# A change to a kernel

A Trainium2 kernel in Tile. Each change is traced through the code before it is run; then its result is given, and at the end why.

## The inputs

From the reference program:

~~~python
D_MODEL = 1024
BATCH = 1
SEQ = 256
DEPTH = 2
N_META = 16
CONV_GROUPS = 8
CONV_GROUP_DIM = 64
D_CONV = CONV_GROUPS * CONV_GROUP_DIM
CONV_WIDTH = 3
MLA_HEADS = 8
QK_NOPE = 64
QK_ROPE = 32
V_HEAD = 64
Q_LORA = 256
KV_LORA = 128
D_MLA = MLA_HEADS * V_HEAD
ROPE_BASE = 10000.0
Q_BLOCK = 128
NEG_INF = -1e30
D_FF = 2816
N_BRANCH = 2
ALPHA = (2 * DEPTH) ** 0.25
BETA = (8 * DEPTH) ** -0.25
LN_EPS = 1e-5
RMS_EPS = 1e-6
IN_SPLITS = (D_CONV, D_CONV, D_CONV, Q_LORA, KV_LORA, QK_ROPE, D_MODEL, D_MODEL)
D_IN = sum(IN_SPLITS)
CHUNK = 64
N_BRANCH_2 = 3
POOL_GROUPS = 4
POOL_GW = 128
POOL_W = POOL_GROUPS * POOL_GW
POOL_WINDOWS = (2, 4, 8, 16)
ML_HEADS = 4
ML_DH = 128
ML_W = ML_HEADS * ML_DH
CONV_W = 4
FOX_HEADS = 8
FOX_DH = 64
FOX_W = FOX_HEADS * FOX_DH
N_EXPERTS = 8
TOP_K = 2
D_FF_EXPERT = 3584
MOE_BLOCK = 128
NORM_EPS = 1e-6
IN_SIZES = (POOL_W, ML_W, ML_W, ML_W, ML_W, ML_HEADS, ML_HEADS, FOX_W, FOX_W, FOX_W, FOX_HEADS, N_BRANCH_2 * D_MODEL)
def setup_inputs(seed=0):
    out = dict(first_inputs(seed))
    for name, value in second_inputs(seed + 1).items():
        if name != "x":
            out[name + "_2"] = value
    return out
def setup_inputs(seed=0):
    import zlib
    import numpy as np
    out = dict(_drawn_inputs(seed))
    spreads = {}
    factors = {'mix_b_gate': 8.0,
     'q_norm_g': 8.0,
     'kv_norm_g': 6.786,
     'ml_b_i_2': 64.0,
     'moe_b_router_2': 3.671}
    for name, (base, spread) in spreads.items():
        noise = np.random.default_rng([zlib.crc32(name.encode()), seed]).standard_normal(out[name].shape)
        drawn = base * np.exp(spread * noise) if base else spread * noise
        out[name] = __import__('jax').numpy.asarray(drawn.astype(out[name].dtype))
    for name, factor in factors.items():
        out[name] = (out[name] * factor).astype(out[name].dtype)
    return out
~~~

## The kernel

This version passes the check below. Parts that the changes do not touch are left out, as marked.

~~~python
from contextlib import ExitStack
import numpy as np
import concourse.bass as bass
import concourse.tile as tile
from concourse import mybir
from concourse._compat import with_exitstack
F32 = mybir.dt.float32
F32R = mybir.dt.float32r
BF16 = mybir.dt.bfloat16
U32 = mybir.dt.uint32
I32 = mybir.dt.int32
AF = mybir.ActivationFunctionType
OP = mybir.AluOpType
AX = mybir.AxisListType
D = 1024
SEQ = 256
META = 16
TF = SEQ + META
TA = TF + 2
L = 2
KD = D // 128
D_FF = 2816
MF = D_FF // 128
ALPHA = (2 * L) ** 0.25
LN_EPS = 1e-5
RMS_EPS = 1e-6
HEADS = 8
MLA_SCALE = 96 ** -0.5
FOX_SCALE = 64 ** -0.5
ML_SCALE = 128 ** -0.5
NEG = -1e30
N_EXP = 8
FIRST = 3
FE = 3584
NFE = FE // 512
MFE = FE // 128
EARLY = (5, 12, 20, 27, 35, 44, 54, 64)
POOL_WINDOWS = (2, 4, 8, 16)
P_LNG, P_LNB, P_BG, P_CW, P_QN, P_KN = 0, 24, 48, 64, 76, 78
P1 = 79
Q_MIX, Q_PS, Q_CW, Q_MN, Q_FFN, Q_B16 = 0, 8, 12, 44, 48, 56
P2 = 72
P2_0 = L * P1
P_FIN = P2_0 + L * P2
P_BR = P_FIN + 8
NPV = P_BR + 8
C_ID, C_TRI, C_STR, C_ROPE, C_RC, C_IOTA, C_I8, C_RK = 0, 128, 256, 384, 656, 720, 976, 984
NCV = 1256
@with_exitstack
def model(ctx, tc, a, out, stop=None):
    nc = tc.nc
    def pool(name, bufs, space=None):
        kw = {} if space is None else {"space": space}
        return ctx.enter_context(tc.tile_pool(name=name, bufs=bufs, **kw))
    cpool = pool("const", 1)
    wpool = pool("wts", 1)
    hpool = pool("hid", 1)
    ps = pool("ps", 4, bass.MemoryType.PSUM)
    cst = cpool.tile([128, NCV], F32, name="cst")
    pv = cpool.tile([128, NPV], F32, name="pv")
    ones = cpool.tile([128, 128], F32, name="ones")
    onesd = cpool.tile([128, 128], F32, name="onesd")
    identb = cpool.tile([128, 128], BF16, name="identb")
    mqkb = cpool.tile([128, 128], BF16, name="mqkb")
    mstb = cpool.tile([128, 128], BF16, name="mstb")
    selb = cpool.tile([96, 8], BF16, name="selb")
# ... lines 67 to 69 left out
    h = hpool.tile([128, KD, TF], F32, tag="h", name="h0")
    cnt = [0]
    def nm(s):
        cnt[0] += 1
        return f"{s}{cnt[0]}"
    def par(c, rows=slice(0, 128)):
        return pv[rows, c:c + 1]
    def psum(tag="mm"):
        return ps.tile([128, 512], F32, tag=tag, name=nm(tag), bufs={"mm": 3, "at": 3, "ov": 2}[tag])
    TMP = {"t": 6, "fx": 4, "cv": 4, "cw": 2, "sg": 2, "d": 2, "pp": 3}
    BASE = ("t", "fx", "sq", "aq", "ax", "r", "mr", "wgb")
    phase = [None]
    def tmp(n=TF, dt=F32, tag="t", bufs=None):
        bufs = TMP[tag] if bufs is None else bufs
        return (tpool if tag in BASE else phase[0]).tile([128, n], dt, tag=tag, name=nm(tag), bufs=bufs)
    def split(dh, dl, src):
        nc.scalar.copy(dh, src)
        nc.vector.tensor_sub(dl, src, dh.bitcast(F32))
    def parts_of(raw):
        w = tuple(wpool.tile([128, 1024], F32R, tag=t, name=nm(t), bufs=5)[:, :raw.shape[1]] for t in ("wh", "wl"))
        with ExitStack() as st:
            if behind and behind[0] > 0:
                behind[0] -= 1
            elif behind:
                for i in behind[1:]:
                    st.enter_context(tc.issue_after(i))
                behind.clear()
            split(w[0], w[1], raw)
        return w
    behind = []
    raws = [wpool] * 3
    def load_parts(src):
        n = 1
        for d in src.shape[1:]:
            n *= d
        raws.append(raws.pop(0))
        raw = raws[-1].tile([128, 2048], F32, tag="raw", name=nm("raw"), bufs=raws.count(raws[-1]))
        dst = raw[:, :n]
        if len(src.shape) == 3:
            dst = dst.rearrange("p (a b) -> p a b", b=src.shape[2])
        nc.sync.dma_start(dst, src)
        return [parts_of(raw[:, c:min(c + 1024, n)]) for c in range(0, n, 1024)]
    class Stream:
        def __init__(self, src, early={}):
            self.src, self.at, self.parts, self.early = src, -1, None, early
        def slot(self, i):
            if i // 2 != self.at:
                self.at = i // 2
                e = self.early.get(self.at)
                self.parts = load_parts(self.src[self.at]) if e is None else [parts_of(t) for t in e]
            return self.parts[i % 2]
        def tile(self, i):
            c = slice(i % 8 * 128, i % 8 * 128 + 128)
            return tuple(w[:, c] for w in self.slot(i // 8))
    def linear(o, ws, i, x, nk):
        for k in range(nk):
            mm3(o, ws.tile(i + k), x(k), k == 0, k == nk - 1)
        return o
    def mm3(o, w, x, start, stop):
        nc.tensor.matmul(o, w[0], x[0], start=start, stop=False)
        nc.tensor.matmul(o, w[0], x[1], start=False, stop=False)
        nc.tensor.matmul(o, w[1], x[0], start=False, stop=stop)
    def mm3r(o, x, w, start, stop):
        nc.tensor.matmul(o, x[0], w[0], start=start, stop=False)
        nc.tensor.matmul(o, x[1], w[0], start=False, stop=False)
        nc.tensor.matmul(o, x[0], w[1], start=False, stop=stop)
    def fmm(o, lhsT, rhs, start=True, stop=True):
        nc.tensor.matmul(o, lhsT, rhs, start=start, stop=stop)
    sctx = ctx.enter_context(ExitStack())
    gpool = pool("parts", 1)
    spool = pool("s4", 12)
    tpool = sctx.enter_context(tc.tile_pool(name="tmp", bufs=1))
    def hl_tiles():
        return tuple(gpool.tile([128, KD, TA], F32R, tag=t, name=nm(t)) for t in ("hh", "hl"))
    class Hidden:
        def __init__(self, norm, c0, g=None, b=None, eps=None, tokens=False):
            self.norm, self.c0, self.g, self.b, self.eps, self.tokens = norm, c0, g, b, eps, tokens
            self.n = TF - c0
            self.i = 0
        def begin(self):
            self.hh, self.hl = hl_tiles()
            if self.norm == "ln":
                for j, c in enumerate((self.g, self.b)):
                    col, dh = pv[:, c:c + KD, None], self.hh[:, :, TF + j:TF + j + 1]
                    nc.vector.tensor_copy(dh, col)
                    nc.vector.tensor_sub(self.hl[:, :, TF + j:TF + j + 1], col, dh.bitcast(F32))
        def x(self, c0=None):
            e = TA if self.norm == "ln" else TF
            c0 = self.c0 if c0 is None else c0
            return lambda k: (self.hh[:, k, c0:e], self.hl[:, k, c0:e])
        def cols(self, c0=None):
            return (TA if self.norm == "ln" else TF) - (self.c0 if c0 is None else c0)
        def add(self, x):
            n, i, c0 = self.n, self.i, self.c0
            if i == 0:
                self.begin()
            dh, dl = self.hh[:, i, c0:TF], self.hl[:, i, c0:TF]
            self.i += 1
            if self.norm is None:
                split(dh, dl, x)
                return
            g = par(self.g + i)
            self.last = nc.scalar.activation(dh, x, AF.Copy, scale=g).ins
            nc.vector.scalar_tensor_tensor(dl, x, g, dh.bitcast(F32), op0=OP.mult, op1=OP.subtract)
            mean = self.norm == "ln"
            q = tmp(tag="sq", bufs=2)[:, :n]
            nc.scalar.activation(q, x, AF.Square)
            if i == 0:
                self.aq, self.ax = q, x
            elif i < KD - 1:
                for a, b in (("aq", q), ("ax", x)):
                    if a == "aq" or mean:
                        o = tmp(tag=a, bufs=1)[:, :n] if i == 1 else getattr(self, a)
                        nc.gpsimd.tensor_add(o, getattr(self, a), b)
                        setattr(self, a, o)
            if i == KD - 1 and self.tokens:
                o = psum("ov")
                for b in range(2):
                    ts = slice(128 * b, 128 * b + 128)
                    fmm(o[:, b:b + 1], self.aq[:, ts], onesd[:, :1], True, False)
                    fmm(o[:, b:b + 1], q[:, ts], onesd[:, :1], False, True)
                self.r = gpool.tile([128, 2], F32, tag="rt", name=nm("rt"), bufs=2)
                inv_sqrt(self.r, o[:, :2], self.eps)
                return
            if self.tokens:
                return
            if i == KD - 2:
                self.s2 = psum("ov")[:, :n]
                fmm(self.s2, onesd, self.aq, True, False)
                if mean:
                    self.s1 = psum("ov")[:, :n]
                    fmm(self.s1, onesd, self.ax, True, False)
            if i == KD - 1:
                if mean:
                    fmm(self.s1, onesd, x, False, True)
                fmm(self.s2, onesd, q, False, True)
                self.scales()
        def scales(self):
# ... lines 208 to 210 left out
            rn = r[:, c0:]
            v = self.s2
            if self.norm == "ln":
                self.mr = tmp(tag="mr", bufs=1)
                mn = self.mr[:, c0:]
                m2 = tmp()[:, :n]
                nc.scalar.activation(m2, self.s1, AF.Square)
                v = tmp()[:, :n]
                nc.vector.tensor_sub(v, self.s2, m2)
            self.done = inv_sqrt(rn, v, self.eps)
            if self.norm == "ln":
                nc.vector.scalar_tensor_tensor(mn, self.s1, -1.0, rn, op0=OP.mult, op1=OP.mult)
        def fix(self, o, c0=None):
            c0 = self.c0 if c0 is None else c0
            n = TF - c0
            if self.norm is None:
                return o[:, :n], None
            t = tmp(tag="fx")[:, :n]
            nc.vector.tensor_mul(t, o[:, :n], self.r[:, c0:])
            if self.norm == "rms":
                return t, None
            w = tpool.tile([128, 2], F32, tag="wgb", name=nm("wgb"), bufs=6)
            nc.vector.tensor_copy(w, o[:, n:n + 2])
            nc.vector.scalar_tensor_tensor(t, self.mr[:, c0:], w[:, 0:1], t, op0=OP.mult, op1=OP.add)
            return t, w[:, 1:2]
        def finish(self, parts=None, nxt=None):
            c0 = self.c0
            for k in range(KD):
                x = h[:, k, c0:]
                nc.vector.tensor_mul(x, x, self.r[:, c0:])
                nc.vector.tensor_add(x, x, self.mr[:, c0:])
                with ExitStack() as st:
                    if nxt is not None and k:
                        st.enter_context(tc.issue_after(nxt.last))
                    nc.scalar.activation(x, x, AF.Identity, scale=par(self.g + k), bias=par(self.b + k))
                if parts is not None:
                    split(parts[0][k // 4][:, k % 4, :self.n], parts[1][k // 4][:, k % 4, :self.n], x)
                if nxt is not None:
                    nxt.add(x)
            if nxt is not None:
                behind[:] = [5] + nxt.done
        def by_token(self):
            o = psum("at")
            for b in range(2):
                nc.tensor.transpose(o[:, b:b + 1], self.r[0:1, META + 128 * b:META + 128 * b + 128], ident[0:1, 0:1])
            t = gpool.tile([128, 2], F32, tag="rt", name=nm("rt"), bufs=2)
            nc.vector.tensor_copy(t, o[:, :2])
            return t
    def inv_sqrt(dst, v, eps, scale=1.0, t=None):
        t = tmp()[:, :dst.shape[1]] if t is None else t
        nc.vector.tensor_scalar(t, v, scale, eps, op0=OP.mult, op1=OP.add)
        nc.scalar.activation(dst, t, AF.Ln)
        e = nc.scalar.activation(dst, dst, AF.Exp, scale=-0.5)
        nc.vector.tensor_mul(t, t, dst)
        nc.vector.scalar_tensor_tensor(t, t, -0.5, dst, op0=OP.mult, op1=OP.mult)
        v = nc.vector.scalar_tensor_tensor(dst, t, 1.5, dst, op0=OP.add, op1=OP.mult)
        return [e.ins, v.ins]
    def log_exp_table():
        tc.keep_in_program_order(nc.scalar.preload_act_table_set("natural_log_exp_and_others"))
    def s4(dt=F32, tag="s4", bufs=None):
        return spool.tile([128, 4, TF], dt, tag=tag, name=nm(tag), bufs=bufs)
    def residual(m, o, nxt, scale):
        hm = h[:, m, nxt.c0:]
        if scale == 1.0:
            nc.vector.tensor_add(hm, o, hm)
        else:
            nc.vector.scalar_tensor_tensor(hm, hm, scale, o, op0=OP.mult, op1=OP.add)
        nxt.add(hm)
    def parts(t, n):
        return lambda k: (t[0][k // 4][:, k % 4, :n], t[1][k // 4][:, k % 4, :n])
    def ffn(hid, up_src, down_src, nxt, scale, early={}, hook=None):
        c0 = hid.c0
        n = TF - c0
        ln = hid.norm == "ln"
        x, w, fix = hid.x(), hid.cols(), hid.fix
        if ln:
            normed = tuple([s4(F32R, tag=t, bufs=2) for _ in range(2)] for t in ("m", "rg"))
            hid.finish(normed)
        ah, al = [], []
        ws = Stream(up_src, early)
        for m in range(MF):
            if m == 3 and hook is not None:
                hook()
            if m == FIRST and ln:
                x, w, fix = parts(normed, n), n, lambda o: (o, None)
            if m % 4 == 0:
                ah.append(s4(F32R))
                al.append(s4(F32R))
            g, u = (linear(psum(t)[:, :w], ws, 16 * m + 8 * j, x, KD) for j, t in enumerate(("mm", "at")))
            g, gb = fix(g)
            s = tmp()[:, :n]
            nc.scalar.activation(s, g, AF.Silu, bias=0.0 if gb is None else gb)
            ub = None
            if hid.norm != "rms":
                u, ub = fix(u)
            act = tmp()[:, :n]
            if ub is None:
                nc.vector.tensor_mul(act, u, s)
            else:
                nc.vector.scalar_tensor_tensor(act, u, ub, s, op0=OP.add, op1=OP.mult)
            split(ah[-1][:, m % 4, :n], al[-1][:, m % 4, :n], act)
        log_exp_table()
        ws = Stream(down_src)
        for m in range(KD):
            o = linear(psum()[:, :n], ws, MF * m, parts((ah, al), n), MF)
            if hid.norm == "rms":
                o, _ = fix(o)
            residual(m, o, nxt, scale)
    def sigmoid(dst, src, nbias=None):
        nc.scalar.activation(dst, src, AF.Exp, scale=-1.0, bias=0.0 if nbias is None else nbias)
        nc.vector.tensor_scalar(dst, dst, 1e18, 1.0, op0=OP.min, op1=OP.add)
        nc.scalar.activation(dst, dst, AF.Ln)
        nc.scalar.activation(dst, dst, AF.Exp, scale=-1.0)
        return dst
# ... lines 325 to 362 left out
        for i, (s, sh) in enumerate(srcs):
# ... lines 364 to 374 left out
    def mixer1(l, hid, nxt):
        c0, cq0 = hid.c0, nxt.c0
        n = TF - cq0
        pb = l * P1
        wi = Stream(a["w_in1"][l])
        at = [0]
        def chunk(cs):
            i = at[0]
            at[0] += KD
            return hid.fix(linear(psum()[:, :hid.cols(cs)], wi, i, hid.x(cs), KD), cs)
# ... lines 385 to 387 left out
        krs, sh = chunk(0)
        krs2 = tmp()
        nc.scalar.activation(krs2, krs, AF.Identity, bias=sh)
# ... lines 391 to 440 left out
        for hd in range(HEADS):
            o = psum()[:, :n]
            for k in range(2):
                mm3(o, wuq.tile(2 * hd + k), (cq[:, k, :n], cq[:, 2 + k, :n]), k == 0, k == 1)
# ... lines 445 to 450 left out
        def scores(s, hd, q0, nk):
            nq = nk - q0
            q, k = qT[hd // 4][:, hd % 4], kT[hd // 4][:, hd % 4]
            fmm(s, q[:, q0:nk], k[:, :nk], True, False)
            fmm(s[:, q0:], identb[:nq, :nq], mqkb[:nq, :nq], False, True)
        attention(qtiles, cq0, scores, lambda b, kn, hd: vt[b][:kn, hd * 64:hd * 64 + 64], ym)
        for j in range(2, 4):
            conv(j)
        hid.finish()
        def gate(dst, i):
            t, sh = chunk(cq0)
            nb = tmp(1, tag="nb", bufs=4)
            nc.vector.scalar_tensor_tensor(nb, sh, -1.0, par(pb + P_BG + i), op0=OP.mult, op1=OP.subtract)
            return sigmoid(dst, t, nb)
        mt = [s4(tag="m", bufs=2) for _ in range(2)]
        rt = [s4(tag="rg", bufs=2) for _ in range(2)]
        wb = Stream(a["w_brc"][l])
        for j in range(KD):
            e = gate(tmp(tag="sg")[:, :n], j)
            o = linear(psum()[:, :n], wb, 4 * j, parts(([yc[0]], [yc[1]]), n), 4)
            nc.vector.tensor_mul(mt[j // 4][:, j % 4, :n], o, e)
        for j in range(KD):
            gate(rt[j // 4][:, j % 4, :n], 8 + j)
        mh = [s4(F32R), s4(F32R)]
        ml = [s4(F32R), s4(F32R)]
        wb = Stream(a["w_brm"][l])
        for j in range(KD):
            r = rt[j // 4][:, j % 4, :n]
            o = linear(psum()[:, :n], wb, 4 * j, parts(([ym[0]], [ym[1]]), n), 4)
            nc.vector.tensor_mul(r, o, r)
            nc.vector.tensor_add(r, r, mt[j // 4][:, j % 4, :n])
            split(mh[j // 4][:, j % 4, :n], ml[j // 4][:, j % 4, :n], r)
        wo = Stream(a["w_o"][l])
        for j in range(KD):
            residual(j, linear(psum()[:, :n], wo, KD * j, parts((mh, ml), n), KD), nxt, ALPHA)
    def mixer2(l, hid, nxt, ahead=None):
        n, c0 = SEQ, META
        pb = P2_0 + l * P2
        wi = Stream(a["w_in2"][l])
        at = [0]
        hh, hl = hid.hh, hid.hl
        rt_ = hid.by_token()
        def chunk():
            i = at[0]
            at[0] += KD
            return linear(psum()[:, :n], wi, i, hid.x(), KD)
        def tokens(o, b, x, w, start, stop):
            tk = slice(c0 + 128 * b, c0 + 128 * b + 128)
            mm3r(o, (hh[:, x, tk], hl[:, x, tk]), w, start, stop)
        def values(src):
            ws = Stream(src)
            o = [psum(), psum()]
            for k in range(KD):
                s = ws.slot(k // 2)
                cs = slice(k % 2 * 512, k % 2 * 512 + 512)
                for b in range(2):
                    tokens(o[b], b, k, (s[0][:, cs], s[1][:, cs]), k == 0, k == KD - 1)
            v = s4().rearrange("p a b -> p (a b)")[:, :1024].rearrange("p (a b) -> p a b", a=2)
            for b in range(2):
                nc.scalar.activation(v[:, b], o[b], AF.Copy, scale=rt_[:, b:b + 1])
            return v
        wg = load_parts(a["w_gt2"][l])[0]
        o = psum("at")
        for k in range(KD):
            ks = slice(k * 16, k * 16 + 16)
            mm3(o[:16, :n], (wg[0][:, ks], wg[1][:, ks]), hid.x()(k), k == 0, k == KD - 1)
        t = tmp()
        nc.scalar.copy(t[:16, :n], o[:16, :n])
        o = psum("at")
        for b in range(2):
            nc.tensor.transpose(o[:, b * 16:b * 16 + 16], t[:16, b * 128:b * 128 + 128], ident[:16, :16])
        gt = tmp(32, tag="gt", bufs=1).rearrange("p (b j) -> p b j", b=2)
        for b in range(2):
            nc.vector.scalar_tensor_tensor(gt[:, b], o[:, b * 16:b * 16 + 16], rt_[:, b:b + 1],
                                           pv[:, pb + Q_B16:pb + Q_B16 + 16], op0=OP.mult, op1=OP.add)
        f = gt[:, :, 4:16]
        lf = tmp(24, tag="lf", bufs=1).rearrange("p (b j) -> p b j", b=2)
        t = tmp(24, tag="lg", bufs=1).rearrange("p (b j) -> p b j", b=2)
        nc.vector.scalar_tensor_tensor(t, f, -1.0, f, op0=OP.mult, op1=OP.max)
        nc.scalar.activation(t, t, AF.Exp, scale=-1.0)
        nc.scalar.activation(t, t, AF.Ln, bias=1.0)
        nc.vector.scalar_tensor_tensor(lf, f, 0.0, t, op0=OP.min, op1=OP.subtract)
        o = psum("at")
        fmm(o[:, :12], tri, lf[:, 0])
        fmm(o[:, 12:24], ones, lf[:, 0], True, False)
        fmm(o[:, 12:24], tri, lf[:, 1], False, True)
        ai = tmp(8, tag="ai", bufs=1).rearrange("p (b j) -> p b j", b=2)
        nc.vector.tensor_sub(ai, gt[:, :, :4], o[:, :24].rearrange("p (b j) -> p b j", b=2)[:, :, :4])
        def thrice(x):
            m = x.shape[2]
            t = tmp(192).rearrange("p (b i j) -> p b i j", b=2, i=3)
            nc.gpsimd.memset(t, 0.0)
            nc.vector.tensor_copy(t[:, :, :, :m], x[:, :, None].to_broadcast([128, 2, 3, m]))
            return t.rearrange("p b i j -> p b (i j)")
        def rows(x):
            m = x.shape[2]
            o = psum("at")
            fmm(o[:m, :128], x[:, 0], tri)
            fmm(o[:m, 128:256], x[:, 0], ones, True, False)
            fmm(o[:m, 128:256], x[:, 1], tri, False, True)
            return o[:m, :256]
        def pieces(tag, src):
            t = phase[0].tile([96, n], BF16, tag=tag, name=nm(tag), bufs=1)
            nc.scalar.copy(t, src)
            nc.gpsimd.tensor_sub(src, src, t)
            nc.scalar.copy(t[32:64], src[32:64])
            nc.scalar.copy(t[64:], src[64:])
            nc.gpsimd.tensor_sub(src[64:], src[64:], t[64:])
            nc.scalar.copy(t[64:], src[64:])
            return t
        fr = tmp(tag="fr", bufs=1)[:96, :n]
        nc.scalar.activation(fr, rows(thrice(lf[:, :, 4:])), AF.Copy, scale=-1.0)
        fr = pieces("frb", fr)
        br = tmp(tag="br", bufs=1)[:4, :n]
        nc.scalar.copy(br, rows(lf[:, :, :4]))
        o = psum("at")
        ai3 = thrice(ai)
# ... lines 568 to 570 left out
        for t in cm:
            nc.gpsimd.memset(t[:96, :128], 0.0)
        nc.vector.tensor_scalar_max(cm[0][:96, 128:], o[:96, :n], 0.0)
        for i in range(8):
            s, d = cm[i % 2], cm[1 - i % 2]
            nc.vector.tensor_max(d[:96, 128:], s[:96, 128:], s[:96, 128 - (1 << i):128 + SEQ - (1 << i)])
        mr = cm[0][:96, 128:]
        nm_ = tmp(tag="fr", bufs=1)[:96, :n]
        nmt = tmp(tag="nm", bufs=1)[:4, :n]
        nc.vector.tensor_scalar_mul(nm_, mr, -1.0)
        nc.vector.scalar_tensor_tensor(nmt, mr[:4], -1.0, br, op0=OP.mult, op1=OP.subtract)
        o = psum("at")
        for b in range(2):
            nc.tensor.transpose(o[:, 4 * b:4 * b + 4], nmt[:, b * 128:b * 128 + 128], ident[:4, :4])
        em = tmp(8, tag="em", bufs=1)
        nc.scalar.activation(em, o[:, :8], AF.Exp)
        nm_ = pieces("nmb", nm_)
        def pick(r):
            return selb[:, r:r + 1].to_broadcast([96, 128])
        up, wa, wc = s4(), s4(), s4()
        for t in (up, wa, wc):
            nc.gpsimd.memset(t[:, :, :16], 0.0)
        for j in range(4):
            nc.vector.tensor_mul(up[:, j, 16:], chunk(), hid.r[:, c0:])
        src = up
        for i, dst in enumerate((wa, wc, wa, wc)):
            nc.gpsimd.tensor_add(dst[:, i:, 16:], src[:, i:, 16:], src[:, i:, 16 - (1 << i):TF - (1 << i)])
            src = dst
        fq, fk = s4(), s4()
        for t, sc in ((fq, FOX_SCALE), (fk, 1.0)):
            for j in range(4):
                nc.vector.scalar_tensor_tensor(t[:, j, :n], chunk(), sc, hid.r[:, c0:], op0=OP.mult, op1=OP.mult)
        fv = values(a["w_fv2"][l])
        dp = s4(F32R), s4(F32R)
        for g, w in enumerate(POOL_WINDOWS):
            sm, x = (wa, wc)[g % 2][:, g, 16:], up[:, g, 16:]
            t = tmp(16, tag="pw", bufs=2)
            nc.vector.tensor_mul(t, sm[:, :16], cst[:, C_RC + 16 * g:C_RC + 16 * g + 16])
            nc.vector.tensor_sub(t, t, x[:, :16])
            nc.vector.scalar_tensor_tensor(sm, sm, 1.0 / w, x, op0=OP.mult, op1=OP.subtract)
            nc.vector.tensor_copy(sm[:, :16], t)
            split(dp[0][:, g, :n], dp[1][:, g, :n], sm)
        wg = load_parts(a["w_pg"][l])[0]
        yp = s4(F32R), s4(F32R)
        for g in range(4):
            o = psum()[:, :n]
            gs = slice(g * 128, g * 128 + 128)
            mm3(o, (wg[0][:, gs], wg[1][:, gs]), (dp[0][:, g, :n], dp[1][:, g, :n]), True, True)
            t = tmp()[:, :n]
            nc.vector.tensor_scalar_mul(t, o, par(pb + Q_PS + g))
            split(yp[0][:, g, :n], yp[1][:, g, :n], t)
        qk = s4(), s4()
        for i, t in enumerate(qk):
            for j in range(4):
                u, _ = hid.fix(chunk())
                w = pb + Q_CW + 4 * i + j
                y = tmp(tag="cw")[:, :n]
                nc.vector.tensor_scalar_mul(y, u, par(w + 24))
# ... lines 629 to 637 left out
        def scores(s, hd, q0, nk):
            r0 = 64 * (hd % 2)
            fmm(s, fq[r0:r0 + 64, hd // 2, q0:nk], fk[r0:r0 + 64, hd // 2, :nk], True, False)
            fmm(s, pick(hd), fr[:, :nk], False, False)
            fmm(s[:, q0:], identb, mqkb, False, True)
# ... lines 643 to 645 left out
        for hd in range(4):
            hs = slice(hd * 128, hd * 128 + 128)
            pp = []
            for b in range(2):
# ... lines 650 to 657 left out
                p = tmp(tag="pp")[:, :m]
                nc.vector.scalar_tensor_tensor(p, o[:, :m], ML_SCALE, d, op0=OP.mult, op1=OP.mult)
                pp.append(p)
            num = psum("ov")
            for b in range(2):
                fmm(num[:, 128 * b:n], mv[:, b, hs], pp[b], b == 0, b == 1)
                for s in range(b + 1):
                    fmm(dn[:, 4 * b + hd:4 * b + hd + 1], pp[s][:, 128 * (b - s):128 * (b - s) + 128], ones[:, :1],
                        s == 0, s == b)
            nc.scalar.copy(hm[:, hd, :n], num[:, :n])
            q = tmp(tag="d")[:, :n]
            nc.scalar.activation(q, num[:, :n], AF.Square)
            for b in range(2):
                fmm(dn[:, 8 + 4 * b + hd:9 + 4 * b + hd], q[:, 128 * b:128 * b + 128], ones[:, :1])
        fc = tmp(32, tag="fc", bufs=1)
        nc.vector.scalar_tensor_tensor(fc[:, :8], dn[:, :8], -1.0, em, op0=OP.mult, op1=OP.max)
        nc.vector.tensor_max(fc[:, :8], dn[:, :8], fc[:, :8])
        nc.vector.reciprocal(fc[:, :8], fc[:, :8])
        nc.vector.tensor_mul(fc[:, 8:16], fc[:, :8], fc[:, :8])
        nc.vector.tensor_mul(fc[:, 16:24], dn[:, 8:16], fc[:, 8:16])
        inv_sqrt(fc[:, 24:32], fc[:, 16:24], RMS_EPS, 1.0 / 128)
        nc.vector.tensor_mul(fc[:, :8], fc[:, :8], fc[:, 24:32])
        ym = s4(F32R), s4(F32R)
        for hd in range(4):
            o = psum("at")
            for b in range(2):
                fmm(o[:, b * 128:b * 128 + 128], fc[:, 4 * b + hd:4 * b + hd + 1].to_broadcast([128, 128]), ident)
            x = hm[:, hd, :n]
            nc.vector.tensor_mul(x, x, so[:, hd, :n])
            nc.vector.scalar_tensor_tensor(x, x, par(pb + Q_MN + hd), o[:, :n], op0=OP.mult, op1=OP.mult)
            split(ym[0][:, hd, :n], ym[1][:, hd, :n], x)
        mt = [s4(tag="m", bufs=2) for _ in range(2)]
        rt = [s4(tag="rg", bufs=2) for _ in range(2)]
        for j in range(KD):
            sigmoid(rt[j // 4][:, j % 4, :n], hid.fix(chunk())[0])
        wb = Stream(a["w_brp"][l])
        for j in range(KD):
            e = sigmoid(tmp(tag="sg")[:, :n], hid.fix(chunk())[0])
            o = linear(psum()[:, :n], wb, 4 * j, parts(([yp[0]], [yp[1]]), n), 4)
            nc.vector.tensor_mul(mt[j // 4][:, j % 4, :n], o, e)
        wb = Stream(a["w_brf"][l])
        for j in range(KD):
            r, m = rt[j // 4][:, j % 4, :n], mt[j // 4][:, j % 4, :n]
            o = linear(psum()[:, :n], wb, 4 * j, parts(([yf[0]], [yf[1]]), n), 4)
            nc.vector.tensor_mul(r, o, r)
            nc.gpsimd.tensor_add(m, m, r)
        mh = [s4(F32R), s4(F32R)]
        ml = [s4(F32R), s4(F32R)]
        wb = Stream(a["w_brl"][l])
        for j in range(KD):
            e = sigmoid(tmp(tag="sg")[:, :n], hid.fix(chunk())[0])
            o = linear(psum()[:, :n], wb, 4 * j, parts(([ym[0]], [ym[1]]), n), 4)
            nc.vector.tensor_mul(e, o, e)
            nc.vector.tensor_add(e, e, mt[j // 4][:, j % 4, :n])
            split(mh[j // 4][:, j % 4, :n], ml[j // 4][:, j % 4, :n], e)
        wo = Stream(a["w_o2"][l])
        for j in range(KD):
            if j == 1 and ahead is not None:
                ahead()
            residual(j, linear(psum()[:, :n], wo, KD * j, parts((mh, ml), n), KD), nxt, 1.0)
    wr = gpool.tile([128, 2, 64], F32R, tag="wr", name="wr")
    def first_slots():
        def load():
            t = tmp(64)
            nc.sync.dma_start(t, a["w_rt"])
            split(wr[:, 0], wr[:, 1], t)
            for i in (0, 1, 2, 3, 6, 7, 4, 5):
                e, b = divmod(EARLY[i], 6 * NFE)
                early[e][b] = []
                for j in range(2):
                    tag = ("s4", "m", "rg")[max(0, i - 5)]
                    t = s4(tag=tag, bufs=None if tag == "s4" else 2).rearrange("p a b -> p (a b)")[:, :1024]
                    nc.sync.dma_start(t, a["moe"][e, b][:, j * 1024:j * 1024 + 1024])
                    early[e][b].append(t)
        early = [{}, {}]
        return early, load
    def experts(hid, early):
        nonlocal tpool
        base = META
        hh, hl = hid.hh, hid.hl
# ... lines 738 to 740 left out
        rpool = mctx.enter_context(tc.tile_pool(name="route", bufs=1))
        def keep(n, dt=F32):
            return rpool.tile([128, n], dt, tag=nm("k"), name=nm("keep"))
# ... lines 744 to 803 left out
        epool = mctx.enter_context(tc.tile_pool(name="exp", bufs=1))
        raws.append(epool)
        def et(n, tag, dt=F32, bufs=2):
            return epool.tile([128, n], dt, tag=tag, name=nm(tag), bufs=bufs)
        todo, now = [], [0]
        def later(n, f):
            todo.append((now[0] + n, f))
        def tick(n=1):
            now[0] += n
            while True:
                due = [x for x in todo if x[0] <= now[0]]
                if not due:
                    break
                x = min(due, key=lambda x: x[0])
                todo.remove(x)
                x[1]()
        def onehot(cols, r):
            m = len(cols)
            d = et(512, "oh", F32R)[:, :256 * m].rearrange("p (b s) -> p b s", b=2)
            for i, (pcol, scol) in enumerate(cols):
                for b in range(2):
                    nc.vector.tensor_scalar(d[:, b, i * 128:i * 128 + 128], cst[:, C_IOTA + r:C_IOTA + r + 128],
                                            pcol(b), scol(b), op0=OP.is_equal, op1=OP.mult)
            return d
# ... lines 828 to 834 left out
            def step(k):
                o = psum()
                for i in range(2):
                    for b in range(2):
                        nc.tensor.matmul(o[:, i * 256:i * 256 + w], ht[i][:, b, k * 128:k * 128 + 128], d[:, b],
                                         start=b == 0, stop=b == 1)
                nc.scalar.copy(xg[0][k // 4][:, k % 4, :w], o[:, :w])
                nc.vector.tensor_copy(xg[1][k // 4][:, k % 4, :w], o[:, 256:256 + w])
            return xg, [lambda k=k: step(k) for k in range(KD)]
        def back(d, gcol):
            o = psum("at")
            for b in range(2):
                nc.tensor.transpose(o[:, b * 128:b * 128 + 128], d[:, b].bitcast(F32), ident)
            for b in range(2):
                fmm(o[:, 256:258], d[:, b].bitcast(F32), gcol(b), b == 0, b == 1)
            dt = et(256, "dt", F32R)
            nc.scalar.copy(dt, o[:, :256])
            gs = et(2, "gs")
            nc.vector.tensor_copy(gs, o[:, 256:258])
            return dt, gs
        def expert(w, xg, c, dt, gs, down=(), last=False):
            ah, al = zip(*((s4(F32R), s4(F32R)) for _ in range(4)))
            def silu(f, t, g):
                nc.scalar.activation(t, g, AF.Silu, scale=gs[:, 0:1])
                if last and f == NFE - 1:
                    log_exp_table()
            def mlp(f, g, u):
                t, act = et(512, "sg"), et(512, "act")
                later(2, lambda: silu(f, t, g))
                later(3, lambda: nc.vector.tensor_mul(act, u, t))
                def flip():
                    o = psum("at")
                    for j in range(4):
                        nc.tensor.transpose(o[:, j * 128:j * 128 + 128], act[:, j * 128:j * 128 + 128], ident)
                    fs = slice(f % 2 * 512, f % 2 * 512 + 512)
                    split(flat(ah[f // 2])[:, fs], flat(al[f // 2])[:, fs], o)
                later(5, flip)
# ... lines 872 to 896 left out
            yh, yl = flat(s4(F32R)), flat(s4(F32R))
            def scale(j):
                js = slice(j * 512, j * 512 + 512)
                nc.scalar.activation(yh[:, js], y[j], AF.Copy, scale=gs[:, 1:2])
                nc.vector.scalar_tensor_tensor(yl[:, js], y[j], gs[:, 1:2], yh[:, js].bitcast(F32),
                                               op0=OP.mult, op1=OP.subtract)
            def scatter(k):
                o = psum()
                for j in range(2):
                    for i, x in enumerate((yh, yl)):
                        nc.tensor.matmul(o[:, j * 256:j * 256 + 256], x[:, (k + j) * 128:(k + j) * 128 + 128], dt,
                                         start=i == 0, stop=i == 1)
                hk = h[:, k:k + 2, META:]
                nc.vector.tensor_add(hk, o.rearrange("p (j t) -> p j t", j=2), hk)
# ... lines 911 to 933 left out
        def flat(t):
            return t.rearrange("p a b -> p (a b)")
        def col(t, e):
            return lambda b: t[:, 8 * b + e:8 * b + e + 1]
        def half(d, i):
            return d[:, :, i * 128:i * 128 + 128]
# ... lines 940 to 943 left out
        def way(e, d):
            ways[e] = back(half(d, e % 2), lambda b: gr[:, b, e])
# ... lines 946 to 948 left out
        for e in range(N_EXP):
# ... lines 950 to 956 left out
            expert(Stream(a["moe"][e], early[e] if e < 2 else {}), xg, e % 2 * 128, *ways[e], down, e == N_EXP - 1)
            xg = nxt or xg
        tick(100)
        final()
        n = nc.values_load(mosti[0:1, 0:1], min_val=0, max_val=SEQ)
        with tc.If(n > 128):
            with tc.For_i(0, N_EXP, 1) as e:
                cols = et(8, "cols", bufs=1)
                for i, t in enumerate((pos, sel)):
                    nc.vector.tensor_copy(cols[:, 2 * i:2 * i + 2].rearrange("p (b e) -> p b e", e=1),
                                          t.rearrange("p (b e) -> p b e", b=2)[:, :, bass.ds(e, 1)])
                nc.vector.tensor_copy(cols[:, 4:8].rearrange("p (b e j) -> p b e j", b=2, e=1), gr[:, :, bass.ds(e, 1)])
                d = onehot([(lambda b: cols[:, b:b + 1], lambda b: cols[:, 2 + b:3 + b])], 128)
                xg, steps = gather(d, False)
                for fn in steps:
                    fn()
                w = a["moe"][bass.ds(e, 1)].rearrange("e n p f -> (e n) p f")
                expert(Stream(w), xg, 0, *back(d, lambda b: cols[:, 4 + 2 * b:6 + 2 * b]))
                tick(100)
            log_exp_table()
            final()
    def dump(t):
        nc.sync.dma_start(out, t[:, :, META:])
        sctx.close()
    first = wpool.tile([128, 2048], F32, tag="raw", name="first", bufs=3)
    hid = Hidden(None, 0)
    for i in range(2):
        nc.sync.dma_start(h[:, 4 * i:4 * i + 4], a["hT"][:, 4 * i:4 * i + 4])
        nc.sync.dma_start(first[:, i * 1024:i * 1024 + 1024], a["f1u"][0, 0][:, i * 1024:i * 1024 + 1024])
        for k in range(4 * i, 4 * i + 4):
            hid.add(h[:, k])
    def tables():
        nc.sync.dma_start(pv, a["pv"])
        nc.sync.dma_start(cst, a["cst"])
        t = tmp(264)
        nc.sync.dma_start(t, a["msk"])
        nc.vector.memset(ones, 1.0)
        nc.vector.memset(onesd, 1.0 / D)
        nc.vector.tensor_copy(identb, ident)
        nc.vector.tensor_copy(mqkb, t[:, :128])
        nc.vector.tensor_copy(mstb, t[:, 128:256])
        nc.vector.tensor_copy(selb, t[:96, 256:])
    for l in range(L):
        pb = l * P1
        nxt = Hidden("ln", 0, pb + P_LNG, pb + P_LNB, 4 * LN_EPS)
        if l == 0:
            early = {0: [first[:, :1024], first[:, 1024:]]}
            ffn(hid, a["f1u"][l], a["f1d"][l], nxt, 2 * ALPHA, early, tables)
        else:
            ffn(hid, a["f1u"][l], a["f1d"][l], nxt, 2 * ALPHA)
        hid = nxt
        if stop == (l, 0):
            hid.finish()
            dump(h)
            return
        c0 = META if l == L - 1 else 0
        nxt = Hidden("ln", c0, pb + P_LNG + 8, pb + P_LNB + 8, LN_EPS)
        with tc.tile_pool(name=nm("phase"), bufs=1) as phase[0]:
            mixer1(l, hid, nxt)
        hid = nxt
        if stop == (l, 1):
            hid.finish()
            dump(h)
            return
        nxt = Hidden("ln", c0, pb + P_LNG + 16, pb + P_LNB + 16, 4 * LN_EPS)
        ffn(hid, a["f2u"][l], a["f2d"][l], nxt, 2 * ALPHA)
        hid = nxt
        if stop == (l, 2):
            hid.finish()
            dump(h)
            return
    nxt = Hidden("rms", META, P2_0 + Q_MIX, eps=RMS_EPS)
    hid.finish(nxt=nxt)
    hid = nxt
    for l in range(L):
        pb = P2_0 + l * P2
        nxt = Hidden("rms", META, pb + Q_FFN, eps=RMS_EPS, tokens=l == L - 1)
        with tc.tile_pool(name=nm("phase"), bufs=1) as phase[0]:
            early, load = first_slots()
            mixer2(l, hid, nxt, load if l == L - 1 else None)
        hid = nxt
        if stop == (2 + l, 0):
            dump(h)
            return
        if l == 0:
            nxt = Hidden("rms", META, pb + P2 + Q_MIX, eps=RMS_EPS)
            ffn(hid, a["fu2"], a["fd2"], nxt, 1.0)
            hid = nxt
        else:
            experts(hid, early)
        if stop == (2 + l, 1):
            dump(h)
            return
def _cols(w):
    k, n = w.shape
    return w.reshape(k // 128, 128, n // 128, 128).transpose(2, 1, 0, 3)
def _flat(c):
    m, _, k, _ = c.shape
    return c.transpose(0, 2, 1, 3).reshape(m * k // 16, 16, 128, 128).transpose(0, 2, 1, 3).reshape(-1, 128, 2048)
def _vec(v):
    return v.reshape(-1, 128).T
def _constants():
# ... lines 1059 to 1063 left out
    f = np.float32(1.0) / np.float32(10000.0) ** (np.arange(0, 32, 2, dtype=np.float32) / np.float32(32))
    ang = np.arange(TF, dtype=np.float32)[:, None] * f[None]
    co, si = np.cos(ang).T, np.sin(ang).T
    co, si = np.concatenate([co, co]), np.concatenate([-si, si])
    c[64:, C_ROPE:C_ROPE + TF] = np.concatenate([co, si]) * np.float32(MLA_SCALE)
    c[:, C_RK:C_RK + TF] = np.concatenate([co, co, si, si])
    t = np.arange(SEQ)
# ... lines 1071 to 1075 left out
def _masks():
    i = np.arange(128)
    m = np.where(i[None] <= i[:, None], 0.0, NEG)
    return np.concatenate([m, m.T, i[:, None] % 32 == np.arange(8)], 1).astype(np.float32)
# ... lines 1080 to 1101 left out
def pack(v):
# ... lines 1103 to 1109 left out
    def each(f, *ws):
        return np.stack([f(*(w[l] for w in ws)) for l in range(ws[0].shape[0])])
    def up(g, u):
        return np.stack([_cols(g), _cols(u)], 2).reshape(MF, 128, 2048)
    def linear(w):
        return _flat(_cols(w))
    def win1(w):
        kr, sw = w[:, 1920:1952], np.concatenate([w[:, 1936:1952], w[:, 1920:1936]], 1)
        cs = [w[:, 1792:1920], kr, kr, sw, sw, w[:, 1536:1792]]
        for j in range(4):
            cs += [w[:, o + 128 * j:o + 128 * j + 128] for o in (1024, 512, 0)]
        return linear(np.concatenate(cs + [w[:, 1952:]], 1))
    def uq(w):
        w = w.reshape(256, HEADS, 96)
        return linear(np.concatenate([w, w[:, :, 80:], w[:, :, 64:80]], 2).reshape(256, 1024))[0]
    def ukv(w):
        w = w.reshape(128, HEADS, 128)
        return np.concatenate([w[:, :, :64].reshape(128, 512), w[:, :, 64:].reshape(128, 512)], 1)
# ... lines 1128 to 1137 left out
    def win2(w):
        cs = [w[:, o:o + 512] for o in (0, 2568, 3080, 512, 1024, 2048)]
        return linear(np.concatenate(cs + [w[:, 6160:], w[:, 4112:6160]], 1))
    def rows(w):
        return w.reshape(KD, 128, -1).transpose(1, 0, 2).reshape(128, -1)
    def vals(w):
        return rows(w).reshape(128, 2, 2048).transpose(1, 0, 2)
# ... lines 1145 to 1161 left out
def kernel(**inputs):
    import concourse.bacc as bacc
    from concourse.bass_utils import run_bass_kernel_spmd
    nc = bacc.Bacc("TRN2", target_bir_lowering=False, num_devices=1)
    arrays = {f"in_{k}": x for k, x in pack(inputs).items()}
    args = {k[3:]: nc.dram_tensor(k, x.shape, mybir.dt.from_np(x.dtype), kind="ExternalInput").ap()
            for k, x in arrays.items()}
    out = nc.dram_tensor("out", (128, KD, SEQ), F32, kind="ExternalOutput").ap()
    with tile.TileContext(nc) as tc:
        model(tc, args, out)
    got = run_bass_kernel_spmd(nc, [arrays], core_ids=[0]).results[0]["out"]
    return got.transpose(2, 1, 0).reshape(1, SEQ, D)
~~~

## The check

Each version is built for the chip and then run in the instruction-level simulator with its race detector on. The run must end, and the outputs must be finite and agree with the reference within bounds. A version can fail by a data race, a semaphore race, a deadlock, NaN or inf, wrong values, a read of memory that it has not written, or a refusal by the build. The simulator fills memory that was never written with NaN and refuses most reads of bytes that still belong to an earlier tile. Tile gives a tile its slot at its first write; tiles of one tag take their slots in the order in which the code first writes them, while other ready work may be reordered; a deadlock over slots is found when the kernel is built. The race detector takes semaphore waits and drains, with what follows from them, as order. Queue order serves between TensorE's matmuls and transposes, except in the row-tile case below; on another engine it does not order a compute instruction's write after an earlier compute instruction's read, whatever the distance. It also counts as data races, when nothing orders them, two engines on one PSUM bank and 32-partition quadrant, reads included; two matmuls from different row tiles of one tiling mode into one bank and quadrant; and two Pool instructions in which different Q7 cores both read or both write the same 16 partitions, the cores being counted from each operand's start partition. A wait on an engine's compute instruction covers its earlier compute instructions. Most reads of SBUF or PSUM bytes last written under another tensor's name are refused, padding included.

## Change 1, to the kernel above

~~~diff
--- before.py
+++ after.py
@@ -43,7 +43,9 @@
 P2_0 = L * P1
 P_FIN = P2_0 + L * P2
 P_BR = P_FIN + 8
-NPV = P_BR + 8
+P_CG = P_BR + 8
+P_CB = P_CG + 8
+NPV = P_CB + 8
 C_ID, C_TRI, C_STR, C_ROPE, C_RC, C_IOTA, C_I8, C_RK = 0, 128, 256, 384, 656, 720, 976, 984
 NCV = 1256
 @with_exitstack
@@ -142,12 +144,15 @@
     def hl_tiles():
         return tuple(gpool.tile([128, KD, TA], F32R, tag=t, name=nm(t)) for t in ("hh", "hl"))
     class Hidden:
-        def __init__(self, norm, c0, g=None, b=None, eps=None, tokens=False):
+        def __init__(self, norm, c0, g=None, b=None, eps=None, tokens=False, aside=False):
             self.norm, self.c0, self.g, self.b, self.eps, self.tokens = norm, c0, g, b, eps, tokens
-            self.n = TF - c0
-            self.i = 0
+            self.n, self.i, self.aside = TF - c0, 0, aside
         def begin(self):
+            if self.aside:
+                self.q = tuple([s4(F32R, tag=t, bufs=2) for _ in range(2)] for t in ("m", "rg"))
+                return
             self.hh, self.hl = hl_tiles()
+            self.q = tuple([t[:, :4], t[:, 4:]] for t in (self.hh, self.hl))
             if self.norm == "ln":
                 for j, c in enumerate((self.g, self.b)):
                     col, dh = pv[:, c:c + KD, None], self.hh[:, :, TF + j:TF + j + 1]
@@ -156,14 +161,16 @@
         def x(self, c0=None):
             e = TA if self.norm == "ln" else TF
             c0 = self.c0 if c0 is None else c0
-            return lambda k: (self.hh[:, k, c0:e], self.hl[:, k, c0:e])
+            return lambda k: self.part(k, slice(c0, e))
+        def part(self, k, cols):
+            return tuple(t[k // 4][:, k % 4, cols] for t in self.q)
         def cols(self, c0=None):
             return (TA if self.norm == "ln" else TF) - (self.c0 if c0 is None else c0)
         def add(self, x):
             n, i, c0 = self.n, self.i, self.c0
             if i == 0:
                 self.begin()
-            dh, dl = self.hh[:, i, c0:TF], self.hl[:, i, c0:TF]
+            dh, dl = self.part(i, slice(c0, TF))
             self.i += 1
             if self.norm is None:
                 split(dh, dl, x)
@@ -220,21 +227,22 @@
             self.done = inv_sqrt(rn, v, self.eps)
             if self.norm == "ln":
                 nc.vector.scalar_tensor_tensor(mn, self.s1, -1.0, rn, op0=OP.mult, op1=OP.mult)
-        def fix(self, o, c0=None):
+        def fix(self, o, c0=None, rows=128):
             c0 = self.c0 if c0 is None else c0
             n = TF - c0
             if self.norm is None:
                 return o[:, :n], None
-            t = tmp(tag="fx")[:, :n]
-            nc.vector.tensor_mul(t, o[:, :n], self.r[:, c0:])
+            t = tmp(tag="fx")[:rows, :n]
+            nc.vector.tensor_mul(t, o[:rows, :n], self.r[:rows, c0:])
             if self.norm == "rms":
                 return t, None
-            w = tpool.tile([128, 2], F32, tag="wgb", name=nm("wgb"), bufs=6)
-            nc.vector.tensor_copy(w, o[:, n:n + 2])
-            nc.vector.scalar_tensor_tensor(t, self.mr[:, c0:], w[:, 0:1], t, op0=OP.mult, op1=OP.add)
+            w = tpool.tile([128, 2], F32, tag="wgb", name=nm("wgb"), bufs=6)[:rows]
+            nc.vector.tensor_copy(w, o[:rows, n:n + 2])
+            nc.vector.scalar_tensor_tensor(t, self.mr[:rows, c0:], w[:, 0:1], t, op0=OP.mult, op1=OP.add)
             return t, w[:, 1:2]
-        def finish(self, parts=None, nxt=None):
+        def finish(self, parts=None, nxt=None, gb=None):
             c0 = self.c0
+            g, b = gb or (self.g, self.b)
             for k in range(KD):
                 x = h[:, k, c0:]
                 nc.vector.tensor_mul(x, x, self.r[:, c0:])
@@ -242,7 +250,7 @@
                 with ExitStack() as st:
                     if nxt is not None and k:
                         st.enter_context(tc.issue_after(nxt.last))
-                    nc.scalar.activation(x, x, AF.Identity, scale=par(self.g + k), bias=par(self.b + k))
+                    nc.scalar.activation(x, x, AF.Identity, scale=par(g + k), bias=par(b + k))
                 if parts is not None:
                     split(parts[0][k // 4][:, k % 4, :self.n], parts[1][k // 4][:, k % 4, :self.n], x)
                 if nxt is not None:
@@ -483,20 +491,19 @@
         wo = Stream(a["w_o"][l])
         for j in range(KD):
             residual(j, linear(psum()[:, :n], wo, KD * j, parts((mh, ml), n), KD), nxt, ALPHA)
-    def mixer2(l, hid, nxt, ahead=None):
+    def mixer2(l, hid, nxt, ahead=None, raw=None):
         n, c0 = SEQ, META
         pb = P2_0 + l * P2
         wi = Stream(a["w_in2"][l])
         at = [0]
-        hh, hl = hid.hh, hid.hl
-        rt_ = hid.by_token()
-        def chunk():
+        early = raw or hid
+        def chunk(x=hid):
             i = at[0]
             at[0] += KD
-            return linear(psum()[:, :n], wi, i, hid.x(), KD)
+            return linear(psum()[:, :x.cols()], wi, i, x.x(), KD)
         def tokens(o, b, x, w, start, stop):
             tk = slice(c0 + 128 * b, c0 + 128 * b + 128)
-            mm3r(o, (hh[:, x, tk], hl[:, x, tk]), w, start, stop)
+            mm3r(o, hid.part(x, tk), w, start, stop)
         def values(src):
             ws = Stream(src)
             o = [psum(), psum()]
@@ -513,9 +520,21 @@
         o = psum("at")
         for k in range(KD):
             ks = slice(k * 16, k * 16 + 16)
-            mm3(o[:16, :n], (wg[0][:, ks], wg[1][:, ks]), hid.x()(k), k == 0, k == KD - 1)
+            mm3(o[:16, :early.cols()], (wg[0][:, ks], wg[1][:, ks]), early.x()(k), k == 0, k == KD - 1)
         t = tmp()
-        nc.scalar.copy(t[:16, :n], o[:16, :n])
+        if raw is None:
+            nc.scalar.copy(t[:16, :n], o[:16, :n])
+        else:
+            u, sh = raw.fix(o, rows=16)
+            nc.scalar.activation(t[:16, :n], u, AF.Identity, bias=sh)
+        up, wa, wc = s4(), s4(), s4()
+        us = []
+        for j in range(4):
+            u = chunk(early)
+            us.append(u if raw is None else raw.fix(u))
+        if raw is not None:
+            raw.finish(nxt=hid, gb=raw.post)
+        rt_ = hid.by_token()
         o = psum("at")
         for b in range(2):
             nc.tensor.transpose(o[:, b * 16:b * 16 + 16], t[:16, b * 128:b * 128 + 128], ident[:16, :16])
@@ -587,11 +606,13 @@
         nm_ = pieces("nmb", nm_)
         def pick(r):
             return selb[:, r:r + 1].to_broadcast([96, 128])
-        up, wa, wc = s4(), s4(), s4()
         for t in (up, wa, wc):
             nc.gpsimd.memset(t[:, :, :16], 0.0)
-        for j in range(4):
-            nc.vector.tensor_mul(up[:, j, 16:], chunk(), hid.r[:, c0:])
+        for j, u in enumerate(us):
+            if raw is None:
+                nc.vector.tensor_mul(up[:, j, 16:], u, hid.r[:, c0:])
+            else:
+                nc.vector.scalar_tensor_tensor(up[:, j, 16:], u[0], u[1], hid.r[:, c0:], op0=OP.add, op1=OP.mult)
         src = up
         for i, dst in enumerate((wa, wc, wa, wc)):
             nc.gpsimd.tensor_add(dst[:, i:, 16:], src[:, i:, 16:], src[:, i:, 16 - (1 << i):TF - (1 << i)])
@@ -988,6 +1009,9 @@
     def tables():
         nc.sync.dma_start(pv, a["pv"])
         nc.sync.dma_start(cst, a["cst"])
+        for dst, c in ((P_CG, P_LNG), (P_CB, P_LNB)):
+            c += (L - 1) * P1 + 16
+            nc.vector.tensor_mul(pv[:, dst:dst + 8], pv[:, c:c + 8], pv[:, P2_0 + Q_MIX:P2_0 + Q_MIX + 8])
         t = tmp(264)
         nc.sync.dma_start(t, a["msk"])
         nc.vector.memset(ones, 1.0)
@@ -1018,22 +1042,24 @@
             hid.finish()
             dump(h)
             return
-        nxt = Hidden("ln", c0, pb + P_LNG + 16, pb + P_LNB + 16, 4 * LN_EPS)
+        if l == L - 1:
+            nxt = Hidden("ln", c0, P_CG, P_CB, 4 * LN_EPS)
+            nxt.post = pb + P_LNG + 16, pb + P_LNB + 16
+        else:
+            nxt = Hidden("ln", c0, pb + P_LNG + 16, pb + P_LNB + 16, 4 * LN_EPS)
         ffn(hid, a["f2u"][l], a["f2d"][l], nxt, 2 * ALPHA)
         hid = nxt
         if stop == (l, 2):
-            hid.finish()
+            hid.finish(gb=hid.post if l == L - 1 else None)
             dump(h)
             return
-    nxt = Hidden("rms", META, P2_0 + Q_MIX, eps=RMS_EPS)
-    hid.finish(nxt=nxt)
-    hid = nxt
+    raw, hid = hid, Hidden("rms", META, P2_0 + Q_MIX, eps=RMS_EPS, aside=True)
     for l in range(L):
         pb = P2_0 + l * P2
         nxt = Hidden("rms", META, pb + Q_FFN, eps=RMS_EPS, tokens=l == L - 1)
         with tc.tile_pool(name=nm("phase"), bufs=1) as phase[0]:
             early, load = first_slots()
-            mixer2(l, hid, nxt, load if l == L - 1 else None)
+            mixer2(l, hid, nxt, load if l == L - 1 else None, raw if l == 0 else None)
         hid = nxt
         if stop == (2 + l, 0):
             dump(h)
~~~

### Trace

1. The hunks in order.
   - `NPV` grows by 16 columns (`P_CG`, `P_CB`); the `pv` tile and its DMA get wider.
   - `Hidden` gains `aside`. Its `begin` then takes two `s4` tiles of tag "m" and two of tag "rg" (`bufs=2` each) in place of `hh`/`hl`, and `self.q` holds them as lists of four-chunk halves.
   - `x`, the new `part` and `add` index `self.q` by `k // 4` and `k % 4`.
   - `fix` gains `rows`; `finish` gains `gb`.
   - `mixer2` gains `raw`. The gate and four pool chunks are computed early from `raw`, then `raw.finish(nxt=hid, gb=raw.post)` and `hid.by_token()` run. `up`, `wa`, `wc` are created earlier, and `us` keeps the four chunks.
   - The loop that fills `up` reads `us`.
   - `tables` multiplies columns of `pv` into `P_CG` and `P_CB`.
   - The driver gives the last ln `Hidden` the combined columns and `post`, and makes the first rms `Hidden` with `aside=True`.

2. The wider `pv`. `nc.sync.dma_start(pv, a["pv"])` needs an array of `NPV` columns. `_params` and `pack` are left out, so whether the array follows `NPV` cannot be read here. The added `tensor_mul` reads columns that the DMA has just written and writes `P_CG`/`P_CB` after it; Tile orders it by the tile's accesses. `P_LNG` with `c += 79 + 16` names columns 95..102 for gain, and `P_LNB` 119..126 for bias, matching `pb + P_LNG + 16` and `pb + P_LNB + 16` for l = 1. The inputs agree.

3. Algebra of the raw path. `add` stores x times g times q, with q the mix gain; `begin` stores the combined g and b columns at `TF` and `TF + 1`. `raw.fix` yields W·(ln without bias, times q) with the bias sum returned as `w[:, 1:2]`. Adding that and multiplying by `hid.r` equals the old normed product. For the gates, `activation(t[:16, :n], u, AF.Identity, bias=sh)` adds it and `rt_` scales after the transpose. `finish` uses `raw.post`, so `h` gets the true layer norm. The values agree.

4. Operands of `raw.fix(o, rows=16)`. `o[:16, :258]` is one PSUM bank and `o[:16, 256:258]` holds the two extra columns. `self.r[:16, 16:]` and `mr[:16, 16:]` are 256 wide. All start at partition 0, with at most one tensor input from PSUM per instruction, the limit the Trainium skill's PSUM page sets for VectorE. These are legal.

5. Are `hh`/`hl` free when needed? For l = 0, `mixer2`'s `nxt` calls `hl_tiles()` at its first `residual`. `raw`'s readers are the gate and four chunks, all earlier, so the one slot of each tag is released. `aside` keeps `hid` out of them.

6. Tags "fx" and "wgb" at l = 0. The gate takes one "fx" and releases it after the copy into `t`. The four `us` then hold four of four "fx" and four of six "wgb" until `up` is filled. No `fix` call is printed between there and the `up` loop, and the `up` loop needs `hid.r`, which comes from `finish`. It drains.

7. Tag "mm" at l = 1, where `raw is None`. `us.append(u)` keeps four `psum()` tiles with three slots. Does that close a cycle? The reader needs `us[0]`, `hid.r` and the slot of `up`, none of which visibly comes from chunk 3. Tile may place that ready work before the blocked matmul, so a schedule exists as far as the printed lines show (lines 568 to 570, which create `cm`, are left out). This stays a weak suspicion.

8. Tags "m" and "rg" at l = 0. Who holds them? The preceding `ffn` took two "m" and two "rg" for `normed`; they are last read in the up loop and are released. Then `raw.finish(nxt=hid)` calls `hid.add`, whose `begin` makes `q[0]` = two "m" tiles (high parts) and `q[1]` = two "rg" tiles (low parts). `split` is not used here, but the activation and `scalar_tensor_tensor` write both: i = 0 fills the first of each, i = 4 the second. Both slots of each tag are now occupied by `hid`.

9. Until when? `chunk(x=hid)` reads `hid.x()`, hence `part(k, ...)` over k = 0..7, so every chunk reads all four tiles. Chunks after the pool ones: q and k of fox (8), `qk` (8), those in left-out lines, then 8 for `rt`, 8 in the `w_brp` loop, and 8 in the `w_brl` loop. `values` reads them through `tokens` too. The last reader of each tile is chunk j = 7 of the `w_brl` loop.

10. Who asks for the same slots earlier? `mt = [s4(tag="m", bufs=2) for _ in range(2)]` and `rt = [s4(tag="rg", bufs=2) for _ in range(2)]` are unchanged. First trip of the gate loop: `sigmoid(rt[0][:, 0, :n], hid.fix(chunk())[0])` begins with the Exp into `rt[0]`, its first write, which needs an "rg" slot. Both belong to `hid.q[1]`, released only after the last `w_brl` chunk.

11. Can those later chunks go ahead without `rt[0]`? Chunk j = 0 leaves its "mm" tile to `fix`, which writes an "fx" tile that the blocked Exp must read. Chunks 1, 2, 3 take the other three "fx" slots, and their Exps also target `rt[0]`. Chunk 4's `fix` needs a fifth "fx" and blocks, keeping its PSUM tile. Chunks 5 and 6 fill the remaining two of three "mm" slots. Chunk 7 has no "mm" slot. The 16 chunks after it have none either, as tiles of one tag are first written in code order. So `hid.q[1]` is never fully read.

12. Does reordering help? The cycle is: Exp into `rt[0]` ← release of `hid.q[1][0]` or `hid.q[1][1]` ← last `w_brl` chunk ← "mm" slot ← `fix` ← "fx" slot ← Exp into `rt[0]`. Every edge is a data or slot dependence, so no order of ready work breaks it. `mt` has the same fault independently: `tensor_mul(mt[0], o, e)` needs an "m" slot, which `hid.q[0]` holds until the last `w_brl` chunk, while the blocked products keep their `o` in "mm" and `e` in "sg", so the later chunks find no slot. Layer l = 1 uses `hh`/`hl` and does not meet this.

13. Weighing. The `pv` width rests on unseen lines, and the four "mm" tiles of step 7 can be scheduled around. The "rg" and "m" cycle at l = 0 is certain on every schedule, and Tile finds a deadlock over slots when the kernel is built, before any value is computed. The forecast is a deadlock at `rt[0]`.

Verdict before the run: it deadlocks (chance of passing: 3 in 100).

### Result

The version deadlocked.

~~~text
DeadlockException: Deadlock detected!
Tile rg2453_15645 (needed by I-15684, InstActivation from kernel.py::328) is waiting for a slot of tag 'rg' of pool 's4' (bufs=2); all of that tag's slots are held by rg2142_14126, rg2143_14127.
Tile fx2479_15826 (needed by I-15827, InstTensorTensor from kernel.py::236) is waiting for a slot of tag 'fx' of pool 'tmp' (bufs=4); all of that tag's slots are held by fx2461_15682, fx2463_15713, fx2470_15754, fx2472_15785.
Tile mm2489_15904 (needed by I-15905, InstMatmult from kernel.py::131) is waiting for a slot of tag 'mm' of pool 'ps' (bufs=3); all of that tag's slots are held by mm2473_15791, mm2480_15832, mm2482_15863.
Tile wh2512_16051 (needed by I-16053, InstTensorCopy from kernel.py::88) is waiting for a slot of tag 'wh' of pool 'wts' (bufs=5); all of that tag's slots are held by wh2486_15870, wh2494_15939, wh2496_15943, wh2501_15980, wh2503_15984.
Tile raw2542_16263 (needed by I-16264, InstDMACopy from kernel.py::112) is waiting for a slot of tag 'raw' of pool 'wts' (bufs=3); all of that tag's slots are held by raw2511_16049, raw2524_16151, raw2531_16192.
If the tiles on a line above must be live at the same time, raise bufs= for their tag or give some of them another tag.
  line 1196, in kernel: with tile.TileContext(nc) as tc:
~~~

## Trying a fix

Step 12 found it: the message's `rg2453` is `rt[0]`, and holders `rg2142` and `rg2143` are `hid.q[1]`. `mt` has the same fault. At l = 0 both need storage that `hid.q` does not hold; the idle `hh`/`hl` slots supply it and keep `aside`.

~~~diff
--- before.py
+++ after.py
@@ -142,6 +142,6 @@
     spool = pool("s4", 12)
     tpool = sctx.enter_context(tc.tile_pool(name="tmp", bufs=1))
-    def hl_tiles():
-        return tuple(gpool.tile([128, KD, TA], F32R, tag=t, name=nm(t)) for t in ("hh", "hl"))
+    def hl_tiles(dt=F32R):
+        return tuple(gpool.tile([128, KD, TA], dt, tag=t, name=nm(t)) for t in ("hh", "hl"))
     class Hidden:
         def __init__(self, norm, c0, g=None, b=None, eps=None, tokens=False, aside=False):
@@ -708,6 +708,9 @@
             nc.vector.scalar_tensor_tensor(x, x, par(pb + Q_MN + hd), o[:, :n], op0=OP.mult, op1=OP.mult)
             split(ym[0][:, hd, :n], ym[1][:, hd, :n], x)
-        mt = [s4(tag="m", bufs=2) for _ in range(2)]
-        rt = [s4(tag="rg", bufs=2) for _ in range(2)]
+        if hid.aside:
+            mt, rt = ([t[:, :4], t[:, 4:]] for t in hl_tiles(F32))
+        else:
+            mt = [s4(tag="m", bufs=2) for _ in range(2)]
+            rt = [s4(tag="rg", bufs=2) for _ in range(2)]
         for j in range(KD):
             sigmoid(rt[j // 4][:, j % 4, :n], hid.fix(chunk())[0])
~~~

The early chunks release raw's `hh` and `hl` before `rt` and `mt` are written, and `nxt.begin` needs those slots only after the last `w_brl` sum. Shape and element size match, so no space is added. At l = 1 the old tiles remain. The main risk is a fault hidden behind this one: four `us` tiles on three "mm" slots at l = 1, where the first reader must run ahead of the fourth chunk. Left-out lines could also matter. Chance of passing: 77 in 100.

The patched version passed the check.

The pass confirms that no slot cycle remains, at l = 0 or l = 1; the patched version was not run on a chip. The patch cures the fault for the check and gives up no part of the change. `nxt`'s first write now follows the last read of `mt`, but the first residual product already needs every `w_brl` result. At l = 1 four `us` tiles still share three "mm" slots, which relies on reordering.

## Why change 1 failed

The rule, from the message and the code: a slot is freed only after the last access of its tile, so a tile that waits for the slot must not stand before that access in the chain of dependences.

In the kernel before the change `mt` and `rt` stood in the same lines with the same tags. They were safe because `hid` lived in `hh` and `hl`, so "m" and "rg" were free by then.

On a chip. The build stops while the instructions are being ordered, so no program exists and nothing reaches a chip.

The trace in hindsight. The forecast was right, and steps 8 to 12 decided it; their count of filled slots agrees with the message. Step 12's "`mt` has the same fault independently" was not run alone, as the message has no "m" line and the patch moves both. Step 7's weak doubt, four kept "mm" tiles with three slots at l = 1, is settled: the patched version keeps them and passes, as the step expected. Step 2 left the width of `pv` open; the patched version keeps the wider `NPV` and passes, so it fits.

To carry over. When a change moves a long-lived value into a tag that already has users, list every later first write under that tag and check that the value's last reader does not depend on that write, counting the slots of the tags between.
